# A change to a kernel

A Trainium2 kernel in raw Bass. Each change is traced through the code before it is run; then its result is given, and at the end why.

## The inputs

From the reference program:

~~~python
D_MODEL = 1024
BATCH = 1
SEQ = 1024
DEPTH = 1
DEC_BATCH = 8
DEC_SEQ = 4
PAST_LEN = 8192
PAGE_SIZE = 128
D_CONV = D_MODEL // 2
D_POOL = D_MODEL - D_CONV
D_MIX = D_CONV + D_POOL
CONV_WIDTH = 31
CONV_CTX = CONV_WIDTH - 1
CONV_HEADS = 8
POOL_WINDOWS = (2, 4, 8, 16)
N_POOL_GROUPS = len(POOL_WINDOWS)
POOL_GROUP = D_POOL // N_POOL_GROUPS
POOL_CTX = max(POOL_WINDOWS) - 1
N_MEM = 256
X_HEADS = 4
X_HEAD_DIM = D_MODEL // X_HEADS
D_FF = 4 * D_MODEL
LN_EPS = 1e-5
DN_ALPHA = (2.0 * DEPTH) ** 0.25
DN_BETA = (8.0 * DEPTH) ** -0.25
kernel_name = "hybrid_conv_pool_xattn_decoder_step"
_drawn_inputs = setup_inputs
def setup_inputs(seed: int = 0) -> dict:
    key = jax.random.key(seed)
    ks = iter(jax.random.split(key, 40))
    nrm = lambda shape, scale: jax.random.normal(next(ks), shape, jnp.float32) * scale
    d_in = 2 * D_CONV + D_POOL
    return {
        "x_prompt": nrm((BATCH, SEQ, D_MODEL), 1.0),
        "x_sample": nrm((DEC_BATCH, DEC_SEQ, D_MODEL), 1.0),
        "mem_prompt": nrm((BATCH, N_MEM, D_MODEL), 1.0),
        "cache_mem_k": nrm((DEPTH, DEC_BATCH, N_MEM, X_HEADS, X_HEAD_DIM), 1.0),
        "cache_mem_v": nrm((DEPTH, DEC_BATCH, N_MEM, X_HEADS, X_HEAD_DIM), DN_BETA),
        "state_conv": nrm((DEPTH, DEC_BATCH, CONV_CTX, D_CONV), 0.5),
        "state_pool": nrm((DEPTH, DEC_BATCH, POOL_CTX, D_POOL), 1.0),
        "w_in": nrm((DEPTH, D_MODEL, d_in), D_MODEL ** -0.5),
        "b_in": nrm((DEPTH, d_in), 0.02),
        "conv_w": nrm((DEPTH, CONV_WIDTH, D_CONV), CONV_WIDTH ** -0.5),
        "conv_b": nrm((DEPTH, D_CONV), 0.02),
        "gn_g": 1.0 + nrm((DEPTH, D_CONV), 0.02),
        "gn_b": nrm((DEPTH, D_CONV), 0.02),
        "pool_w": nrm((DEPTH, N_POOL_GROUPS, POOL_GROUP, POOL_GROUP), POOL_GROUP ** -0.5),
        "pool_scale": 1.0 + nrm((DEPTH, D_POOL), 0.1),
        "w_out": nrm((DEPTH, D_MIX, D_MODEL), D_MIX ** -0.5 * DN_BETA),
        "ln1_g": 1.0 + nrm((DEPTH, D_MODEL), 0.02),
        "ln1_b": nrm((DEPTH, D_MODEL), 0.02),
        "xq_w": nrm((DEPTH, D_MODEL, D_MODEL), D_MODEL ** -0.5),
        "xk_w": nrm((DEPTH, D_MODEL, D_MODEL), D_MODEL ** -0.5),
        "xv_w": nrm((DEPTH, D_MODEL, D_MODEL), D_MODEL ** -0.5 * DN_BETA),
        "xo_w": nrm((DEPTH, D_MODEL, D_MODEL), D_MODEL ** -0.5 * DN_BETA),
        "ln2_g": 1.0 + nrm((DEPTH, D_MODEL), 0.02),
        "ln2_b": nrm((DEPTH, D_MODEL), 0.02),
        "w1": nrm((DEPTH, D_MODEL, D_FF), D_MODEL ** -0.5),
        "b1": nrm((DEPTH, D_FF), 0.02),
        "w2": nrm((DEPTH, D_FF, D_MODEL), D_FF ** -0.5 * DN_BETA),
        "b2": nrm((DEPTH, D_MODEL), 0.02),
        "ln3_g": 1.0 + nrm((DEPTH, D_MODEL), 0.02),
        "ln3_b": nrm((DEPTH, D_MODEL), 0.02),
    }
def setup_inputs(seed=0):
    import zlib
    import numpy as np
    out = dict(_drawn_inputs(seed))
    spreads = {}
    factors = {'b_in': 2.689,
     'conv_b': 6.293,
     'gn_g': 21.4,
     'gn_b': 22.128,
     'ln1_g': 2.729,
     'ln1_b': 2.741,
     'ln2_g': 2.706,
     'ln2_b': 2.747,
     'b1': 4.62,
     'b2': 18.826,
     'ln3_g': 7.581,
     'ln3_b': 8.015,
     'pool_scale': 3.84}
    for name, (base, spread) in spreads.items():
        noise = np.random.default_rng([zlib.crc32(name.encode()), seed]).standard_normal(out[name].shape)
        drawn = base * np.exp(spread * noise) if base else spread * noise
        out[name] = __import__('jax').numpy.asarray(drawn.astype(out[name].dtype))
    for name, factor in factors.items():
        out[name] = (out[name] * factor).astype(out[name].dtype)
    return out
~~~

## The kernel

This version passes the check below. Parts that the changes do not touch are left out, as marked.

~~~python
from contextlib import ExitStack
import concourse.bass as bass
from concourse import mybir
P = 128
D = 1024
NB = D // P
TP = 1024
SB, ST = 8, 4
TS = SB * ST
T = TP + TS
D_CONV = 512
CB = D_CONV // P
PB = 4
TAPS = 31
CTX = TAPS - 1
WINDOWS = (2, 4, 8, 16)
PCTX = 15
NMEM = 256
# ... lines 19 to 21 left out
GB = FF // P // FFG
# ... lines 23 to 25 left out
CHUNKS = ((0, 384), (384, 768), (768, 1056))
TILES = tuple(128 * t for t in range(8)) + (T - P,)
NT = len(TILES)
SLAB = NB * P
EXT = TP + CTX
DEXT = ST + CTX
# ... lines 32 to 38 stand in the diff
for _name, _n in (("conv_w", CB * TAPS), ("b_in", 12), ("conv_b", 4), ("gn_g", 4), ("gn_b", 4), ("pool_scale", 4),
                  ("ln1_g", 8), ("ln1_b", 8), ("ln2_g", 8), ("ln2_b", 8), ("ln3_g", 8), ("ln3_b", 8),
                  ("b1", 32), ("b2", 8), ("ramp", 4 * 16), ("eps", 1), ("inv_d", 1), ("half", 2)):
    COLS[_name] = _at
    _at += _n
NPAR = _at
RING = 5
NCONST = 3 * P
SIX = {b: 1 for b in range(6)}
LN_MEAN = {6: 2, 7: 1}
def times(n, banks):
# ... lines 50 to 60 stand in the diff
for _g in range(FFG):
    STAGES += [(f"W1{_g}", *LINEAR), (f"W2{_g}", *LINEAR)]
STAGES += [("C3", LN_MEAN, ()), ("T3", SIX, ())]
FREED, FILLED = {}, {}
_n, _f = {b: 0 for b in range(8)}, {b: 0 for b in range(8)}
for _name, _uses, _silent in STAGES:
    FREED[_name], FILLED[_name] = dict(_n), dict(_f)
# ... lines 68 to 70 left out
def decoder_step(nc, xT, memT, slabs, pool_w, params, consts, conv_state, pool_state, dec_kv,
# ... lines 72 to 78 left out
    O_XH = BASE
    O_XL = O_XH + NB * T * 4
    O_Q = O_XL + NB * T * 4
    O_W = O_Q + NB * BLK * 4
    O_KV = O_W + 6 * SLAB * 4
    O_S = O_KV + 32768
    O_PAR = O_S + 4 * T * 4
    O_CON = O_PAR + -(-NPAR // 8) * 32
    O_SMALL = O_CON + NCONST * 4
    def at(name, shape, dt, offset):
        return nc.alloc_sbuf_tensor_at(name, shape, dt, offset=offset)
    xh = at("x_high", [P, NB, T], f32r, O_XH)
    xl = at("x_low", [P, NB, T], f32r, O_XL)
# ... lines 92 to 99 stand in the diff
    kh = at("k_high", [P, NB, NMEM], f32r, O_KV)
    kl = at("k_low", [P, NB, NMEM], f32r, O_KV + 8192)
    kf = at("k_full", [P, NB, NMEM], f32, O_KV + 8192)
    vh = at("v_high", [P, 2, D], f32r, O_KV + 16384)
    vl = at("v_low", [P, 2, D], f32r, O_KV + 24576)
    vf = at("v_full", [P, 2, D], f32, O_KV + 24576)
    s = at("scratch", [P, 4, T], f32, O_S)
    prob = at("prob", [P, 2, HEADS * NMEM], f32, O_S)
    pth = at("prob_t_high", [P, 2, 4, 2 * P], f32r, O_S + 8192)
    ptl = at("prob_t_low", [P, 2, 4, 2 * P], f32r, O_XH)
    qz = at("dec_q", [P, NB, SB, HEADS * ST], f32, O_XH + 2 * T * 4)
    dkv = at("dec_kv", [P, RING, D], f32, O_XH + 3 * T * 4)
# ... lines 112 to 118 stand in the diff
    par = at("params", [P, NPAR], f32, O_PAR)
    con = at("consts", [P, NCONST], f32, O_CON)
    small = at("small", [P, 80], f32, O_SMALL)
    ones = at("ones", [P, 1], f32, O_SMALL + 320)
    poolw = qf[:, CB - 1, BLK - PB * P:BLK]
    inv128, inv64, ident = con[:, 0:P], con[:, P:2 * P], con[:, 2 * P:3 * P]
    def col(name, i=0, n=1):
        c = COLS[name] + i
        return par[:, c:c + n] if isinstance(c, int) else par[:, bass.ds(c, n)]
    ps = [ctx.enter_context(nc.psum_tensor(f"bank{b}", [P, 512], f32)) for b in range(8)]
    sems = {}
    def sem(name):
        if name not in sems:
            sems[name] = ctx.enter_context(nc.semaphore(name))
        return sems[name]
    full = [sem(f"bank_full{b}") for b in range(8)]
    free = [sem(f"bank_free{b}") for b in range(8)]
    split_done, used = sem("split_done"), sem("slab_used")
    class Own:
        def __init__(self, eng, name):
            self.eng, self.sem, self.n = eng, sem(name), 0
        def done(self, ins):
            ins.then_inc(self.sem, 1)
            self.n += 1
            return self.n
        def wait(self, n=None):
            self.eng.wait_ge(self.sem, self.n if n is None else n)
        def link(self, ins):
            self.done(ins)
            self.wait()
    def conv_dec(i):
        return qf[:, i, EXT:EXT + SB * DEXT].rearrange("p (b n) -> p b n", b=SB)
    def pool_dec(g):
        return qf[:, CB + g, PEXT:PEXT + SB * DPEXT].rearrange("p (b n) -> p b n", b=SB)
# ... lines 153 to 156 left out
    def slab_arrived(eng, stage, n, p, c, i, last=2):
        b = 3 * p + c
        if c == last:
            eng.wait_ge(used, n + 1)
        else:
            eng.wait_ge(full[b], FILLED[stage][b] + i + 1)
        return b
# ... lines 164 to 166 left out
    def _(sp):
        def load(n, p):
            sp.dma_start(raw[:, p, :], slabs[bass.ds(n, 1)].rearrange("a p n -> p (a n)")).then_inc(sem(f"raw_in{p}"), 16)
        load(0, 0)
        load(1, 1)
        with sp.Fori(1, (S_XO + 4) // 2) as i:
            for p in range(2):
                sp.wait_ge(split_done, 2 * i + p - 1)
# ... lines 175 to 180 left out
        with sp.Fori((S_XO + 4) // 2, NSLAB // 2) as i:
            for p in range(2):
                sp.wait_ge(split_done, 2 * i + p - 1)
                load(2 * i + p, p)
        for c, (a, z) in enumerate(CHUNKS):
            sp.wait_ge(sem("x_norm"), NB * (6 + c + 1))
            sp.dma_start(yT[:, :, a:z], xf[:, :, a:z]).then_inc(sem("y_out"), 16)
        sp.wait_ge(sem("y_out"), 48)
        sp.wait_ge(sem("k_out"), 16)
        sp.wait_ge(sem("v_out"), 16)
        sp.wait_ge(sem("conv_out"), 32 * CB)
        for g in range(PB):
            sp.wait_ge(sem(f"pool_out{g}"), 32)
    @block.gpsimd
    def _(pool):
        high_done = sem("high_done")
        one = ones[:].broadcast_to([P, SLAB])
        pool.memset(ones[:], 1.0).then_inc(sem("one_set"), 1)
        pool.wait_ge(sem("one_set"), 1)
        def split(n, p, turn):
            pool.wait_ge(sem(f"raw_in{p}"), 16 * (turn + 1))
            if not (isinstance(n, int) and n < 2):
                pool.wait_ge(used, n - 1)
                pool.sem_inc(sem("slot_turned"), 1)
            pool.tensor_tensor(wh[:, p, :], raw[:, p, :], one, ALU.mult).then_inc(high_done, 1)
            pool.wait_ge(high_done, n + 1)
            pool.tensor_tensor(wl[:, p, :], raw[:, p, :], wh[:, p, :].bitcast(f32), ALU.subtract).then_inc(split_done, 1)
        def splits(lo, hi):
            with pool.Fori(lo // 2, hi // 2) as i:
                for p in range(2):
                    split(2 * i + p, p, i)
# ... lines 212 to 241 stand in the diff
            for c, (a, z) in enumerate(CHUNKS):
                for j in range(NB):
                    pool.wait_ge(sem("x_norm_high"), NB * (3 * (n - 1) + c) + j + 1)
                    pool.tensor_tensor(xl[:, j, a:z], xf[:, j, a:z], xh[:, j, a:z].bitcast(f32), ALU.subtract)\
# ... lines 246 to 248 left out
        pool.wait_ge(used, S_XQ + 8)
# ... lines 250 to 263 left out
    def _(pe):
        def take(b, n):
            if not (isinstance(n, int) and n == 0):
                pe.wait_ge(free[b], n)
        def product(out, w_high, w_low, x_high, x_low, first, last):
            pe.matmul(out, w_high, x_high, start=first, stop=False)
            pe.matmul(out, w_high, x_low, start=False, stop=False)
            return pe.matmul(out, w_low, x_high, start=False, stop=last)
        def slab_chunk(stage, p, c, i, parts, a, z, ready, signal):
            b = 3 * p + c
            take(b, FREED[stage][b] + i)
            for k in range(NB):
# ... lines 276 to 279 left out
                last = product(ps[b][:, 0:z - a], wh[:, p, w], wl[:, p, w], high, low, k == 0, k == NB - 1)
            last.then_inc(signal, 1)
        def slab(stage, n, p, i, parts, chunks=CHUNKS, ready=None, after=None):
            pe.wait_ge(split_done, n + 1)
# ... lines 284 to 287 left out
        def pair_by_chunks(stage, n0, ready):
            for c, (a, z) in enumerate(CHUNKS):
                for p in range(2):
                    if c == 0:
                        pe.wait_ge(split_done, n0 + p + 1)
# ... lines 293 to 297 left out
        def x_parts(k, a, z):
# ... lines 299 to 301 left out
        def mem_parts(k, a, z):
            return mem[:, 0, k, a:z], mem[:, 1, k, a:z]
        def pairs(stage, n0, lo, hi, parts, chunks=CHUNKS, ready=None):
            with pe.Fori(lo, hi) as i:
                for p in range(2):
                    slab(stage, n0 + 2 * i + p, p, i, parts, chunks, ready)
# ... lines 308 to 340 stand in the diff
            for c, (a, z) in enumerate(CHUNKS):
                b = 3 * (g % 2) + c
                take(b, FREED["PM"][b] + g // 2)
                w = poolw[:, g * P:(g + 1) * P]
                zp = min(z, TP)
                last = pe.matmul(ps[b][:, 0:zp - a], w, qf[:, CB + g, PCTX + a:PCTX + zp], start=True, stop=True)
                if z > TP:
                    last = pe.matmul(ps[b][:, zp - a:z - a], w, pool_dec(g)[:, :, PCTX:DPEXT], start=True, stop=True)
                last.then_inc(full[b], 1)
        def half_slab(stage, n, p, turn, k0, after=None):
            pe.wait_ge(split_done, n + 1)
            for m in range(2):
                for c, (a, z) in enumerate(CHUNKS):
                    b = 3 * m + c
                    take(b, FREED[stage][b] + turn)
                    for k in range(4):
                        w = slice((m * 4 + k) * P, (m * 4 + k + 1) * P)
                        last = product(ps[b][:, 0:z - a], wh[:, p, w], wl[:, p, w], *q_parts(k0 + k, a, z), k == 0, k == 3)
# ... lines 359 to 391 stand in the diff
                b = 6 + c % 2
                take(b, FREED[f"C{n}"][b] + c // 2)
                pe.matmul(ps[b][:, 0:z - a], inv128, xf[:, 0, a:z], start=True, stop=True).then_inc(full[b], 1)
        def ln_stats(n, c):
            a, z = CHUNKS[c]
            src = s3 if n == 3 else s
# ... lines 398 to 401 left out
            pe.matmul(ps[c][:, 0:z - a], inv64, xf[:, NB - 1, a:z], start=False, stop=True).then_inc(full[c], 1)
# ... lines 403 to 405 left out
            pe.matmul(ps[3 + c][:, 0:z - a], inv64, src[:, 3, a:z], start=False, stop=True).then_inc(full[3 + c], 1)
        pe.wait_ge(sem("mix_low"), PB + CB)
# ... lines 408 to 413 left out
        def x_normed(n):
            def ready(c, k):
# ... lines 416 to 419 left out
        def scores(t):
            for h in range(HEADS):
# ... lines 422 to 425 left out
                for k in range(2):
                    f = 2 * h + k
                    tok = slice(t * P, (t + 1) * P)
                    last = product(ps[b][:, o:o + NMEM], q[:, f, 0, tok], q[:, f, 1, tok], kh[:, f, :], kl[:, f, :],
# ... lines 430 to 432 left out
        def prob_transposes(i, hh):
            for t in range(2):
# ... lines 435 to 437 left out
                for j in range(4):
                    m = (4 * hh + j) * P
                    last = pe.transpose(ps[b][:, j * P:(j + 1) * P], prob[:, t, m:m + P], ident)
# ... lines 441 to 455 left out
        pe.wait_ge(sem("kv_low"), 2)
# ... lines 457 to 467 left out
        ROWS = HEADS * ST
# ... lines 469 to 499 left out
        def dec_pick(n):
            pe.wait_ge(sem("dec_o"), 2 * (n + 1))
            for f in range(NB):
                h = f // 2
                last = pe.matmul(ps[2][:, f * TS + n * ST:f * TS + (n + 1) * ST], dout[:, n % 2, f * P:(f + 1) * P],
# ... lines 505 to 524 left out
        for g in range(FFG):
            n0 = S_FF + g * 2 * GB
# ... lines 527 to 539 left out
            else:
                ln_pivot(3)
                pairs(f"W2{g}", n0 + GB, 1, 3, q_parts)
                last_pair(f"W2{g}", n0 + GB + 6, q_parts, 3)
    @block.scalar
    def _(act):
# ... lines 546 to 571 stand in the diff
                act.wait_ge(sem("u_done"), 2 * i)
            for c, (a, z) in enumerate(CHUNKS):
                b = slab_arrived(act, "A", S_A + 2 * i, 0, c, i)
                act.activation(s[:, 3, a:z], ps[b][:, 0:z - a], ACT.Identity, bias=col("b_in", i)).then_inc(free[b], 1)
            for c, (a, z) in enumerate(CHUNKS):
                b = slab_arrived(act, "A", S_A + 2 * i + 1, 1, c, i)
                act.activation(s[:, 2, a:z], ps[b][:, 0:z - a], ACT.Sigmoid, bias=col("b_in", CB + i)).then_inc(free[b], 1)
            act.wait_ge(sem("u_done"), 2 * (i + 1))
            act.dma_start(conv_p[:, i], qf[:, i, EXT - CTX:EXT]).then_inc(sem("conv_out"), 16)
            act.wait_ge(sem("conv_state_in"), 16 * CB)
            act.dma_start(conv_s[:, i], conv_dec(i)[:, :, ST:DEXT]).then_inc(sem("conv_out"), 16)
        def keep_conv(i):
            act.wait_ge(sem("conv_done"), i + 1)
# ... lines 585 to 595 stand in the diff
                    if z > TP:
                        own.done(ins)
                        ins = act.activation(pool_dec(g)[:, :, PCTX:DPEXT], by_request(ps[b][:, zp - a:z - a]),
                                             ACT.Identity, bias=col("b_in", 2 * CB + g))
# ... lines 600 to 629 stand in the diff
            act.wait_ge(full[banks[2]], FILLED["PM"][banks[2]] + g // 2 + 1)
            for c, (a, z) in enumerate(CHUNKS):
                b = banks[c]
                act.wait_ge(full[b], FILLED["PM"][b] + g // 2 + 1)
                act.activation(qf[:, CB + g, T + a:T + z], ps[b][:, 0:z - a], ACT.Copy, scale=col("pool_scale", g))\
                    .then_inc(free[b], 1)
            for b in banks:
                act.wait_ge(free[b], FREED["PM"][b] + g // 2 + 1)
            act.copy(q[:, CB + g, 0, :], qf[:, CB + g, T:2 * T]).then_inc(sem("mix_high"), 1)
        keep_conv(3)
# ... lines 640 to 664 stand in the diff
            act.copy(q[:, i, 0, :], qf[:, i, T:2 * T]).then_inc(sem("mix_high"), 1)
        def ln(n, scr):
            for c, (a, z) in enumerate(CHUNKS):
                b = 6 + c % 2
                act.wait_ge(full[b], FILLED[f"C{n}"][b] + c // 2 + 1)
                act.copy(scr[:, 2, a:z], ps[b][:, 0:z - a]).then_inc(free[b], 1)
            for j in range(NB - 1):
# ... lines 672 to 674 left out
                act.activation(scr[:, 3, :], xf[:, j, :], ACT.Square).then_inc(sem("ln_sq"), 1)
            act.wait_ge(sem("ln_sq_used"), (NB - 1) * n)
            def square(c):
                a, z = CHUNKS[c]
                act.wait_ge(sem("ln_d7"), 3 * (n - 1) + c + 1)
                act.activation(scr[:, 3, a:z], xf[:, NB - 1, a:z], ACT.Square).then_inc(sem("ln_sq7"), 1)
            def mean_square(c):
                a, z = CHUNKS[c]
                act.wait_ge(full[c], FILLED[f"T{n}"][c] + 1)
                act.activation(scr[:, 0, a:z], ps[c][:, 0:z - a], ACT.Square).then_inc(sem("ln_mean_sq"), 1)
            def std(c):
                a, z = CHUNKS[c]
                act.wait_ge(sem("ln_var"), 3 * (n - 1) + c + 1)
                act.activation(scr[:, 2, a:z], scr[:, 2, a:z], ACT.Sqrt, bias=col("eps")).then_inc(sem("ln_std"), 1)
            def affine(c, half):
                a, z = CHUNKS[c]
                act.wait_ge(sem("ln_scaled"), 2 * (3 * (n - 1) + c) + half + 1)
                for j in range(4 * half, 4 * half + 5):
                    if j < 4 * half + 4:
                        act.activation(xf[:, j, a:z], xf[:, j, a:z], ACT.Identity, scale=col(f"ln{n}_g", j),
                                       bias=col(f"ln{n}_b", j)).then_inc(sem("x_norm"), 1)
# ... lines 696 to 772 left out
        for n in range(SB):
            act.wait_ge(sem("dec_max"), n + 1)
            act.activation(dprob[:, n, :], ps[n % 4][0:R, 0:NMEM], ACT.Exp, bias=small[0:R, 48 + n:49 + n], scale=SCALE,
                           accum_out=small[0:R, 56 + n:57 + n]).then_inc(free[n % 4], 1)
# ... lines 777 to 784 left out
        act.copy(q[:, :, 0, TP:T], ps[2][:, 0:NMEM].rearrange("p (f n) -> p f n", n=TS)).then_inc(sem("o_high"), 1)
        ln(2, s)
        for g in range(FFG):
            stage, n0 = f"W1{g}", S_FF + g * 2 * GB
            for i in range(GB // 2):
                for p in range(2):
                    j = 2 * i + p
                    for c, (a, z) in enumerate(CHUNKS):
                        done = 24 * g + 3 * j + c
                        b = slab_arrived(act, stage, n0 + j, p, c, i)
                        if done >= 6:
                            act.wait_ge(sem("square"), done - 5)
                        act.activation(relu[:, p, a:z], ps[b][:, 0:z - a], ACT.Relu, bias=col("b1", GB * g + j))\
                            .then_inc(free[b], 1)
                        act.wait_ge(sem("square"), done + 1)
                        act.copy(q[:, j, 0, a:z], qf[:, j, T + a:T + z]).then_inc(sem("hidden_high"), 1)
        ln(3, s3)
    @block.vector
# ... lines 803 to 817 stand in the diff
            out = s[:, i % 2, 0:TP]
            if lo == 0:
                dve.wait_ge(sem("u_done"), 2 * (i + 1))
                if i >= 2:
                    dve.wait_ge(sem("conv_kept"), i - 1)
                own.link(ts(out, qf[:, i, 0:TP], col("conv_w", TAPS * i), col("conv_b", i), ALU.mult, ALU.add))
            for k in range(max(lo, 1), hi):
                own.link(stt(out, qf[:, i, k:k + TP], col("conv_w", TAPS * i + k), out, ALU.mult, ALU.add))
            if hi == TAPS:
                dve.wait_ge(sem("conv_state_in"), 16 * CB)
                w = col("conv_w", TAPS * i, TAPS).unsqueeze(1).broadcast_to([P, SB, TAPS])
                tmp = qf[:, i, EXT + SB * DEXT:EXT + SB * DEXT + SB * TAPS].rearrange("p (b n) -> p b n", b=SB)
                dst = by_request(s[:, i % 2, TP:T])
                for t in range(ST):
                    own.link(tt(tmp, conv_dec(i)[:, :, t:t + TAPS], w, ALU.mult))
                    own.link(dve.tensor_reduce(dst[:, :, t:t + 1], tmp, AX, ALU.add))
# ... lines 834 to 841 stand in the diff
            base = CB + g
            while w < WINDOWS[g]:
                j = 2 + (w.bit_length() - 1) % 2
                n, nd = n - w, nd - w
                nxt = s[:, j, 0:n]
                o = 1200 + 160 * (j - 2)
                ndec = qf[:, base, o:o + SB * nd].rearrange("p (b n) -> p b n", b=SB)
                tt(nxt, cur[:, w:w + n], cur[:, 0:n], ALU.add).then_inc(own.sem, 1)
                tt(ndec, cdec[:, :, w:w + nd], cdec[:, :, 0:nd], ALU.add).then_inc(own.sem, 1)
                own.n += 2
                own.wait()
                cur, cdec, w = nxt, ndec, 2 * w
            wn = WINDOWS[g]
            tok = qf[:, base, PCTX:PEXT]
            lead = PCTX - (wn - 1)
            head = small[:, 64:80]
            own.link(tt(head, cur[:, lead:lead + 16], col("ramp", 16 * g, 16), ALU.mult))
            own.link(tt(head, head, tok[:, 0:16], ALU.subtract))
            own.link(stt(tok, cur[:, lead:lead + TP], 1.0 / wn, tok, ALU.mult, ALU.subtract))
            own.link(dve.tensor_copy(tok[:, 0:16], head))
# ... lines 862 to 886 stand in the diff
                b = 3 * m + c
                if b == 5:
                    dve.wait_ge(used, S_E1 + turn + 1)
# ... lines 890 to 918 stand in the diff
                for b, uses in LN_MEAN.items():
                    dve.wait_ge(free[b], FREED[f"C{n}"][b] + uses)
            tt(xf[:, j, :], xf[:, j, :], scr[:, 2, :], ALU.subtract).then_inc(sem("ln_d"), 1)
            dve.wait_ge(sem("ln_d"), k)
# ... lines 923 to 927 left out
            own.wait()
            if j == 0:
                ins = dve.tensor_copy(scr[:, 1, :], scr[:, 3, :])
            else:
                ins = tt(scr[:, 1, :], scr[:, 1, :], scr[:, 3, :], ALU.add)
            ins.then_inc(sem("ln_sq_used"), 1)
            dve.wait_ge(sem("ln_sq_used"), k)
        def ln_last(n, scr, join):
            i0 = 3 * (n - 1)
            def pivoted(c):
                a, z = CHUNKS[c]
                join(c, a, z)
                tt(xf[:, NB - 1, a:z], xf[:, NB - 1, a:z], scr[:, 2, a:z], ALU.subtract).then_inc(sem("ln_d7"), 1)
            def variance(c):
                a, z = CHUNKS[c]
                dve.wait_ge(full[3 + c], FILLED[f"T{n}"][3 + c] + 1)
# ... lines 944 to 948 left out
            def centre(c):
                a, z = CHUNKS[c]
                dve.wait_ge(full[c], FILLED[f"T{n}"][c] + 1)
                for h in range(2):
                    x4 = xf[:, 4 * h:4 * h + 4, a:z]
                    ins = tt(x4, x4, over_blocks(ps[c][:, 0:z - a], 4), ALU.subtract)
# ... lines 955 to 1098 left out
        for g in range(FFG):
            n0 = S_FF + g * 2 * GB
            for j in range(GB):
                p = j % 2
                for c, (a, z) in enumerate(CHUNKS):
                    done = 24 * g + 3 * j + c
# ... lines 1105 to 1124 left out
def kernel(x_prompt, x_sample, mem_prompt, cache_mem_k, cache_mem_v, state_conv, state_pool,
# ... lines 1126 to 1134 left out
    def blocks(w, k=NB):
        w = np.asarray(w)
        return w.reshape(k, P, -1, P).transpose(2, 1, 0, 3).reshape(-1, P, k * P)
# ... lines 1138 to 1140 left out
    win = blocks(w_in[0])
    order = [n for i in range(CB) for n in (i, CB + i)]
    ff = []
    up, down = blocks(w1[0]), np.asarray(w2[0]).reshape(FFG, D, D)
    for g in range(FFG):
# ... lines 1146 to 1152 stand in the diff
        cols.append(np.asarray(v[0]).reshape(-1, P).T)
    ramp = np.array([[1.0 / min(t + 1, w) for t in range(16)] for w in WINDOWS], np.float32).reshape(1, -1)
    fixed = [np.repeat(ramp, P, 0), np.full((P, 1), EPS, np.float32), np.full((P, 1), 1.0 / D, np.float32),
             np.repeat(np.eye(2, dtype=np.float32) / 64, 64, 0)]
    params = np.concatenate(cols + fixed, axis=1)
    consts = np.concatenate([np.full((P, P), 1.0 / P, np.float32),
# ... lines 1159 to 1189 left out
~~~

## The check

Each version is built for the chip and then run in the instruction-level simulator with its race detector on. The run must end, and the outputs must be finite and agree with the reference within bounds. A version can fail by a data race, a semaphore race, a deadlock, NaN or inf, wrong values, a read of memory that it has not written, or a refusal by the build. The simulator fills memory that was never written with NaN and refuses most reads of bytes that still belong to an earlier tile.

## Change 1, to the kernel above

~~~diff
--- before.py
+++ after.py
@@ -32,7 +32,7 @@
 PEXT = TP + PCTX
 DPEXT = ST + PCTX
 BLK = 2 * T
-S_K, S_A, S_P0, S_V, S_P2, S_E1, S_E2, S_XQ, S_XO, S_FF = 0, 8, 16, 18, 26, 28, 32, 36, 44, 52
+S_A, S_P, S_K, S_V, S_E1, S_E2, S_XQ, S_XO, S_FF = 0, 8, 12, 20, 28, 32, 36, 44, 52
 NSLAB = S_FF + FFG * 2 * GB
 COLS = {}
 _at = 0
@@ -50,11 +50,10 @@
     return {b: n * k for b, k in banks.items()}
 LINEAR = (times(4, SIX), (2, 5))
 ONE_BANK = ({0: 4, 3: 4}, (0, 3))
-ONE_PAIR = (SIX, (2, 5))
 HALVES = (times(4, SIX), (5,))
-STAGES = [("K", *ONE_BANK), ("A", *LINEAR), ("P0", *ONE_PAIR), ("V", {0: 4, 3: 4}, (3,)), ("P2", *ONE_PAIR),
-          ("PM", times(2, SIX), ()), ("E1", *HALVES), ("GM", times(2, SIX), ()), ("GS", {6: 1}, ()),
-          ("GT", times(2, SIX), ()), ("E2", *HALVES), ("C1", LN_MEAN, ()), ("T1", SIX, ()),
+STAGES = [("A", *LINEAR), ("P", times(2, SIX), (2, 5)), ("K", *ONE_BANK), ("V", {0: 1, 1: 1, 3: 1, 4: 1}, (3, 4)),
+          ("PM", times(2, SIX), ()), ("E1", *HALVES), ("GM", {6: 6, 7: 6}, ()), ("GV", {6: 6, 7: 6}, ()),
+          ("E2", *HALVES), ("C1", LN_MEAN, ()), ("T1", SIX, ()),
           ("XQ", *LINEAR), ("ATT", {0: 4, 1: 4, 2: 4, 3: 4, 4: 8, 5: 8, 6: 8, 7: 8}, ()),
           ("DEC", {0: 6, 1: 6, 2: 3, 3: 2, 4: 4, 5: 4, 6: 4, 7: 4}, tuple(range(8))), ("XO", *LINEAR), ("C2", LN_MEAN, ()),
           ("T2", SIX, ())]
@@ -92,8 +91,8 @@
     xf = at("x_full", [P, NB, T], f32, O_XL)
     q = at("mix", [P, NB, 2, T], f32r, O_Q)
     qf = at("mix_full", [P, NB, BLK], f32, O_Q)
-    mem = at("mem", [P, 2, NB, NMEM], f32r, O_Q + 6 * BLK * 4)
-    memf = at("mem_full", [P, 2, NB, NMEM], f32, O_Q + 6 * BLK * 4)
+    mem = at("mem", [P, 2, NB, NMEM], f32r, O_KV + 16384)
+    memf = at("mem_full", [P, 2, NB, NMEM], f32, O_KV + 16384)
     raw = at("w_raw", [P, 2, SLAB], f32, O_W)
     wh = at("w_high", [P, 2, SLAB], f32r, O_W + 2 * SLAB * 4)
     wl = at("w_low", [P, 2, SLAB], f32r, O_W + 4 * SLAB * 4)
@@ -112,7 +111,6 @@
     dprob = at("dec_prob", [HEADS * ST, SB, NMEM], f32, O_S)
     dpt = at("dec_prob_t", [P, SB, 2, HEADS * ST], f32, O_S + 8192)
     dout = at("dec_out", [HEADS * ST, 2, D], f32, O_XH)
-    spread = at("gn_spread", [P, 3, NT, P], f32, O_S)
     acc = at("ffn_sum", [P, NB, T], f32, O_KV)
     relu = at("relu", [P, 2, T], f32, O_KV + NB * T * 4)
     s3 = at("ln3_scratch", [P, 4, T], f32, O_XH)
@@ -212,30 +210,39 @@
         def restore(b):
             pool.tensor_tensor(xf[:, b, :], xh[:, b, :].bitcast(f32), xl[:, b, :].bitcast(f32), ALU.add)\
                 .then_inc(sem("x_restored"), 1)
+        def mix_low(b):
+            pool.tensor_tensor(q[:, b, 1, :], qf[:, b, T:2 * T], q[:, b, 0, :].bitcast(f32), ALU.subtract)\
+                .then_inc(sem("mix_low"), 1)
         split(0, 0, 0)
         split(1, 1, 0)
         pool.memset(qf[:, 0:CB, 0:CTX], 0.0).then_inc(sem("pad_done"), 1)
-        pool.memset(qf[:, CB:CB + 2, 0:PCTX], 0.0).then_inc(sem("pad_done"), 1)
-        splits(2, 10)
+        pool.memset(qf[:, CB:NB, 0:PCTX], 0.0).then_inc(sem("pad_done"), 1)
         for i in range(CB):
-            split(10 + 2 * i, 0, 5 + i)
+            split(2 + 2 * i, 0, 1 + i)
             for b in range(6):
                 pool.wait_ge(free[b], FREED["A"][b] + i + 1)
             pool.tensor_tensor(qf[:, i, CTX:EXT], s[:, 3, 0:TP], s[:, 2, 0:TP], ALU.mult).then_inc(sem("u_done"), 1)
             pool.tensor_tensor(conv_dec(i)[:, :, CTX:DEXT], by_request(s[:, 3, TP:T]), by_request(s[:, 2, TP:T]),
                                ALU.mult).then_inc(sem("u_done"), 1)
-            split(11 + 2 * i, 1, 5 + i)
-        splits(18, 28)
-        pool.memset(qf[:, CB + 2:CB + 4, 0:PCTX], 0.0).then_inc(sem("pad_done"), 1)
-        pool.wait_ge(used, S_E1)
-        restore(0)
-        restore(1)
-        split(28, 0, 14)
-        split(29, 1, 14)
-        for b in range(2, NB):
+            split(3 + 2 * i, 1, 1 + i)
+        splits(10, 12)
+        with pool.Fori(S_K // 2, S_E1 // 2) as i:
+            for p in range(2):
+                pool.wait_ge(high_done, 2 * i + p + 1)
+                pool.sem_inc(sem("slot_turned"), 1)
+                pool.tensor_tensor(wl[:, p, :], raw[:, p, :], wh[:, p, :].bitcast(f32), ALU.subtract).then_inc(split_done, 1)
+        splits(28, 30)
+        for g in range(PB):
+            pool.wait_ge(sem("mix_high"), g + 1)
+            mix_low(CB + g)
+        for b in range(4):
             restore(b)
-        splits(30, 36)
-        pool.wait_ge(sem("gn_d"), 3 * CB)
+        split(30, 0, 15)
+        for b in range(4, NB):
+            restore(b)
+        split(31, 1, 15)
+        splits(32, 36)
+        pool.wait_ge(sem("gn_n"), CB)
         pool.memset(inv64, 1.0 / D).then_inc(sem("inv_d_set"), 1)
         splits(36, 38)
         def ln_low(n):
@@ -308,33 +315,32 @@
         def first_pair(stage, n0, parts, chunks=CHUNKS, ready=None):
             for p in range(2):
                 slab(stage, n0 + p, p, 0, parts, chunks, ready if p == 0 else None)
+        def x_ready(c, k):
+            if k % 4 == 0:
+                pe.wait_ge(sem("x_low"), 2 * c + k // 4 + 1)
+        first_pair("A", S_A, x_parts, ready=x_ready)
+        pairs("A", S_A, 1, 4, x_parts)
+        pairs("P", S_P, 0, 2, x_parts)
         MEM = ((0, NMEM),)
         pe.wait_ge(sem("mem_low"), 1)
-        first_pair("K", S_K, mem_parts, MEM)
-        pairs("K", S_K, 1, 4, mem_parts, MEM)
-        def x_ready(c, k):
-            if c == 0:
-                pe.wait_ge(sem("x_low"), k + 1)
-        first_pair("A", S_A, x_parts, ready=x_ready)
-        pairs("A", S_A, 1, 4, x_parts)
-        first_pair("P0", S_P0, x_parts)
-        with pe.Fori(0, 4) as i:
+        pairs("K", S_K, 0, 4, mem_parts, MEM)
+        for i in range(4):
             for p in range(2):
                 pe.wait_ge(split_done, S_V + 2 * i + p + 1)
                 for mt in range(2):
-                    b = 3 * mt
-                    if p == 0:
-                        take(b, FREED["V"][b] + i)
+                    b = 3 * mt + i // 2
+                    if p == 0 and i % 2 == 0:
+                        take(b, FREED["V"][b])
                     m = slice(mt * P, (mt + 1) * P)
+                    o = (i % 2) * 256
                     for k in range(4):
                         w = slice(k * 256, (k + 1) * 256)
-                        last = product(ps[b][:, 0:256], mem[:, 0, 4 * p + k, m], mem[:, 1, 4 * p + k, m],
+                        last = product(ps[b][:, o:o + 256], mem[:, 0, 4 * p + k, m], mem[:, 1, 4 * p + k, m],
                                        wh[:, p, w], wl[:, p, w], p == 0 and k == 0, p == 1 and k == 3)
                     if mt == 1:
                         last.then_inc(used, 1)
-                    elif p == 1:
+                    elif p == 1 and i % 2 == 1:
                         last.then_inc(full[b], 1)
-        first_pair("P2", S_P2, x_parts)
         pe.wait_ge(sem("pool_w_in"), 16)
         for g in range(PB):
             pe.wait_ge(sem("delta_done"), 2 * (g + 1))
@@ -359,33 +365,23 @@
                     last.then_inc(used if b == 5 else full[b], 1)
                     if after and m == 1:
                         after(c)
+        def gn_sums(stage, i, src):
+            for c, (a, z) in enumerate(CHUNKS):
+                u = 3 * i + c
+                b = 6 + u % 2
+                take(b, FREED[stage][b] + u // 2)
+                pe.matmul(ps[b][:, 0:z - a], inv64, src(a, z), start=True, stop=True).then_inc(full[b], 1)
         pe.wait_ge(sem("mix_low"), PB)
-        with pe.Fori(0, 2) as i:
-            for p in range(2):
-                half_slab("E1", S_E1 + 2 * i + p, p, 2 * i + p, CB)
-        def spread_back(stage, bank, i, c, tiles):
-            take(bank, FREED[stage][bank] + i)
-            for t in range(3 * c, min(3 * c + 3, NT)):
-                o = TILES[t] - CHUNKS[c][0]
-                last = pe.transpose(ps[bank][:, o:o + P], tiles[:, t, :], ident)
-            last.then_inc(full[bank], 1)
+        half_slab("E1", S_E1, 0, 0, CB)
         for i in range(CB):
             pe.wait_ge(sem("conv_kept"), i + 1)
-            for c, (a, z) in enumerate(CHUNKS):
-                b = 3 * (i % 2) + c
-                take(b, FREED["GM"][b] + i // 2)
-                pe.matmul(ps[b][:, 0:z - a], inv64, qf[:, i, a:z], start=True, stop=True).then_inc(full[b], 1)
-        take(6, FREED["GS"][6])
+            gn_sums("GM", i, lambda a, z: qf[:, i, a:z])
+        half_slab("E1", S_E1 + 1, 1, 1, CB)
         for i in range(CB):
             pe.wait_ge(sem("gn_sq"), i + 1)
-            for t, t0 in enumerate(TILES):
-                o = (i * NT + t) * 2
-                last = pe.matmul(ps[6][:, o:o + 2], qf[:, i, T + t0:T + t0 + P], col("half", 0, 2), start=True, stop=True)
-        last.then_inc(full[6], 1)
-        for i in range(CB):
-            pe.wait_ge(sem("gn_spread"), i + 1)
-            for c in range(3):
-                spread_back("GT", 3 * (i % 2) + c, i // 2, c, spread[:, i % 3])
+            gn_sums("GV", i, lambda a, z: qf[:, i, T + a:T + z])
+        half_slab("E1", S_E1 + 2, 0, 2, CB)
+        half_slab("E1", S_E1 + 3, 1, 3, CB)
         def ln_pivot(n):
             pe.wait_ge(sem("ln_y"), n)
             for c, (a, z) in enumerate(CHUNKS):
@@ -546,26 +542,24 @@
         own = Own(act, "act_own")
         def load(out, in_, name):
             act.dma_start(out, in_).then_inc(sem(name), 16)
+        for c, (a, z) in enumerate(CHUNKS):
+            for h in range(2):
+                load(xf[:, 4 * h:4 * h + 4, a:z], xT[:, 4 * h:4 * h + 4, a:z], f"x_in{c}{h}")
+            if c == 0:
+                load(par[:], params, "const_in")
+                load(con[:], consts, "const_in")
         load(memf[:, 1], memT, "mem_in")
-        load(par[:], params, "const_in")
-        load(con[:], consts, "const_in")
-        for b in range(NB):
-            load(xf[:, b, :], xT[:, b, :], f"x_in{b}")
         for i in range(CB):
             load(conv_dec(i)[:, :, 0:CTX], conv_state[:, i], "conv_state_in")
-        for g in range(2):
+        for g in range(PB):
             load(pool_dec(g)[:, :, 0:PCTX], pool_state[:, g], "pool_state_in")
         load(poolw, pool_w, "pool_w_in")
+        for c, (a, z) in enumerate(CHUNKS):
+            for h in range(2):
+                act.wait_ge(sem(f"x_in{c}{h}"), 16)
+                act.copy(xh[:, 4 * h:4 * h + 4, a:z], xf[:, 4 * h:4 * h + 4, a:z]).then_inc(sem("x_high"), 1)
         act.wait_ge(sem("mem_in"), 16)
         act.copy(mem[:, 0], memf[:, 1]).then_inc(sem("mem_high"), 1)
-        for j in range(NB):
-            b = slab_arrived(act, "K", S_K + j, j % 2, 0, j // 2, last=0)
-            act.copy(kf[:, j, :], ps[b][:, 0:NMEM]).then_inc(sem("k_full"), 1)
-            act.copy(kh[:, j, :], ps[b][:, 0:NMEM]).then_inc(free[b], 1)
-            act.wait_ge(sem(f"x_in{j}"), 16)
-            act.copy(xh[:, j, :], xf[:, j, :]).then_inc(sem("x_high"), 1)
-        act.wait_ge(sem("k_full"), NB)
-        act.dma_start(kT, kf[:]).then_inc(sem("k_out"), 16)
         act.wait_ge(sem("const_in"), 32)
         for i in range(CB):
             if i >= 1:
@@ -585,11 +579,11 @@
             if i == 0:
                 act.wait_ge(sem("conv_out"), 16 * 2 * CB)
             act.copy(qf[:, i, 0:T], s[:, i % 2, :]).then_inc(sem("conv_kept"), 1)
-        def pool_inputs(stage, n0, g0):
-            for p in range(2):
-                g = g0 + p
+        def pool_inputs(g):
+            p, turn = g % 2, g // 2
+            if True:
                 for c, (a, z) in enumerate(CHUNKS):
-                    b = slab_arrived(act, stage, n0 + p, p, c, 0)
+                    b = slab_arrived(act, "P", S_P + g, p, c, turn)
                     zp = min(z, TP)
                     ins = act.activation(qf[:, CB + g, PCTX + a:PCTX + zp], ps[b][:, 0:zp - a], ACT.Identity,
                                          bias=col("b_in", 2 * CB + g))
@@ -600,30 +594,43 @@
                     ins.then_inc(free[b], 1)
                     if z > TP:
                         own.wait()
-                        act.wait_ge(free[b], FREED[stage][b] + 1)
-                act.wait_ge(free[3 * p], FREED[stage][3 * p] + 1)
-                act.wait_ge(free[3 * p + 1], FREED[stage][3 * p + 1] + 1)
-                act.wait_ge(sem("pool_state_in"), 16 * (2 if g < 2 else 4))
+                        act.wait_ge(free[b], FREED["P"][b] + turn + 1)
+                act.wait_ge(free[3 * p], FREED["P"][3 * p] + turn + 1)
+                act.wait_ge(free[3 * p + 1], FREED["P"][3 * p + 1] + turn + 1)
+                act.wait_ge(sem("pool_state_in"), 16 * PB)
                 act.dma_start(pool_p[:, g], qf[:, CB + g, PEXT - PCTX:PEXT]).then_inc(sem(f"pool_out{g}"), 16)
                 act.dma_start(pool_s[:, g], pool_dec(g)[:, :, ST:DPEXT]).then_inc(sem(f"pool_out{g}"), 16)
+        def slab_high(n):
+            p = n % 2
+            act.wait_ge(sem(f"raw_in{p}"), 16 * (n // 2 + 1))
+            act.wait_ge(used, n - 1)
+            act.copy(wh[:, p, :], raw[:, p, :]).then_inc(sem("high_done"), 1)
         keep_conv(0)
-        pool_inputs("P0", S_P0, 0)
+        for g in range(PB - 1):
+            pool_inputs(g)
+        slab_high(S_K)
+        pool_inputs(PB - 1)
+        slab_high(S_K + 1)
         keep_conv(1)
-        for i in range(4):
-            for mt in range(2):
-                b = 3 * mt
-                if mt == 0:
-                    act.wait_ge(full[b], FILLED["V"][b] + i + 1)
-                else:
-                    act.wait_ge(used, S_V + 2 * i + 2)
-                w = slice(i * 256, (i + 1) * 256)
-                act.copy(vf[:, mt, w], ps[b][:, 0:256]).then_inc(sem("v_full"), 1)
-                act.copy(vh[:, mt, w], ps[b][:, 0:256]).then_inc(free[b], 1)
-        act.wait_ge(sem("v_full"), NB)
+        for j in range(NB):
+            slab_high(S_K + 2 + j)
+            b = slab_arrived(act, "K", S_K + j, j % 2, 0, j // 2, last=0)
+            act.copy(kf[:, j, :], ps[b][:, 0:NMEM]).then_inc(sem("k_full"), 1)
+            act.copy(kh[:, j, :], ps[b][:, 0:NMEM]).then_inc(free[b], 1)
+        act.wait_ge(sem("k_full"), NB)
+        act.dma_start(kT, kf[:]).then_inc(sem("k_out"), 16)
+        for n in range(S_V + 2, S_E1):
+            slab_high(n)
+        act.wait_ge(used, S_E1)
+        for b in (0, 1, 3, 4):
+            mt, i = divmod(b, 3)
+            if mt == 0:
+                act.wait_ge(full[b], FILLED["V"][b] + 1)
+            w = slice(i * 512, (i + 1) * 512)
+            act.copy(vf[:, mt, w], ps[b][:]).then_inc(sem("v_full"), 1)
+            act.copy(vh[:, mt, w], ps[b][:]).then_inc(free[b], 1)
+        act.wait_ge(sem("v_full"), 4)
         act.dma_start(v_out, vf[:]).then_inc(sem("v_out"), 16)
-        for g in range(2, PB):
-            load(pool_dec(g)[:, :, 0:PCTX], pool_state[:, g], "pool_state_in")
-        pool_inputs("P2", S_P2, 2)
         keep_conv(2)
         for g in range(PB):
             banks = [3 * (g % 2) + c for c in range(3)]
@@ -640,25 +647,14 @@
         for i in range(CB):
             act.wait_ge(sem("gn_d"), 3 * (i + 1))
             act.activation(qf[:, i, T:2 * T], qf[:, i, 0:T], ACT.Square).then_inc(sem("gn_sq"), 1)
-        act.wait_ge(full[6], FILLED["GS"][6] + 1)
-        act.activation(small[:, 0:72], ps[6][:, 0:72], ACT.Sqrt, bias=col("eps")).then_inc(free[6], 1)
-        act.wait_ge(sem("gn_rstd"), 1)
         for i in range(CB):
-            if i == 3:
-                act.wait_ge(full[2], FILLED["GT"][2] + 1)
-            src = small[:, 18 * i:18 * (i + 1)].rearrange("p (t g) -> p t g", g=2)
-            for g in range(2):
-                ins = act.copy(spread[:, i % 3, :, 64 * g:64 * (g + 1)],
-                               src[:, :, g:g + 1].broadcast_to([P, NT, 64]))
-                if g == 0:
-                    own.done(ins)
-                else:
-                    own.wait()
-                    ins.then_inc(sem("gn_spread_half"), 1)
-                    act.wait_ge(sem("gn_spread_half"), i + 1)
-                    act.sem_inc(sem("gn_spread"), 1)
+            for c, (a, z) in enumerate(CHUNKS):
+                u = 3 * i + c
+                b = 6 + u % 2
+                act.wait_ge(full[b], FILLED["GV"][b] + u // 2 + 1)
+                act.activation(s[:, i, a:z], ps[b][:, 0:z - a], ACT.Sqrt, bias=col("eps")).then_inc(free[b], 1)
         for i in range(CB):
-            act.wait_ge(sem("gn_n"), 3 * (i + 1))
+            act.wait_ge(sem("gn_n"), i + 1)
             act.activation(qf[:, i, T:2 * T], qf[:, i, 0:T], ACT.Silu, scale=col("gn_g", i), bias=col("gn_b", i))\
                 .then_inc(sem("gn_out"), 1)
             act.wait_ge(sem("gn_out"), i + 1)
@@ -803,15 +799,13 @@
     def _(dve):
         own = Own(dve, "dve_own")
         stt, tt, ts = dve.scalar_tensor_tensor, dve.tensor_tensor, dve.tensor_scalar
+        for c, (a, z) in enumerate(CHUNKS):
+            for h in range(2):
+                dve.wait_ge(sem("x_high"), 2 * c + h + 1)
+                f = slice(4 * h, 4 * h + 4)
+                tt(xl[:, f, a:z], xf[:, f, a:z], xh[:, f, a:z].bitcast(f32), ALU.subtract).then_inc(sem("x_low"), 1)
         dve.wait_ge(sem("mem_high"), 1)
         tt(mem[:, 1], memf[:, 1], mem[:, 0].bitcast(f32), ALU.subtract).then_inc(sem("mem_low"), 1)
-        for j in range(NB):
-            dve.wait_ge(sem("x_high"), j + 1)
-            tt(xl[:, j, :], xf[:, j, :], xh[:, j, :].bitcast(f32), ALU.subtract).then_inc(sem("x_low"), 1)
-        dve.wait_ge(sem("k_out"), 16)
-        dve.wait_ge(free[0], 4)
-        dve.wait_ge(free[3], 4)
-        tt(kl[:], kf[:], kh[:].bitcast(f32), ALU.subtract).then_inc(sem("kv_low"), 1)
         dve.wait_ge(sem("const_in"), 32)
         dve.wait_ge(sem("pad_done"), 2)
         def conv(i, lo=0, hi=TAPS):
@@ -834,8 +828,6 @@
                 ts(s[:, i % 2, TP:T], s[:, i % 2, TP:T], col("conv_b", i), None, ALU.add).then_inc(sem("conv_done"), 1)
         def window(g):
             dve.wait_ge(sem("pool_out%d" % g), 32)
-            if g >= 2:
-                dve.wait_ge(sem("pad_done"), 3)
             src, sdec = qf[:, CB + g, 0:PEXT], pool_dec(g)
             n, nd, w = PEXT, DPEXT, 1
             cur, cdec = src, sdec
@@ -862,25 +854,7 @@
             dve.sem_inc(sem("delta_done"), 1)
             stt(sdec[:, :, PCTX:DPEXT], cdec[:, :, lead:lead + ST], 1.0 / wn, sdec[:, :, PCTX:DPEXT],
                 ALU.mult, ALU.subtract).then_inc(sem("delta_done"), 1)
-        conv(0)
-        conv(1)
-        window(0)
-        window(1)
-        conv(2)
-        dve.wait_ge(sem("v_out"), 16)
-        dve.wait_ge(free[0], FREED["V"][0] + 4)
-        dve.wait_ge(free[3], FREED["V"][3] + 4)
-        tt(vl[:], vf[:], vh[:].bitcast(f32), ALU.subtract).then_inc(sem("kv_low"), 1)
-        window(2)
-        window(3)
-        for g in range(PB):
-            dve.wait_ge(sem("mix_high"), g + 1)
-            tt(q[:, CB + g, 1, :], qf[:, CB + g, T:2 * T], q[:, CB + g, 0, :].bitcast(f32), ALU.subtract)\
-                .then_inc(sem("mix_low"), 1)
-        e1 = Own(dve, "e1_sum")
-        for j in range(NB):
-            lo = 4 * j
-            conv(3, lo, min(lo + 4, TAPS))
+        def e1_join(j):
             dve.wait_ge(sem("x_restored"), j + 1)
             m, turn = j % 2, j // 2
             for c, (a, z) in enumerate(CHUNKS):
@@ -890,29 +864,43 @@
                 else:
                     dve.wait_ge(full[b], FILLED["E1"][b] + turn + 1)
                 stt(xf[:, j, a:z], xf[:, j, a:z], ALPHA, ps[b][:, 0:z - a], ALU.mult, ALU.add).then_inc(free[b], 1)
+        conv(0)
+        conv(1)
+        conv(2)
+        for g in range(PB):
+            window(g)
+        conv(3)
+        e1_join(0)
+        e1_join(1)
         for i in range(CB):
             for c, (a, z) in enumerate(CHUNKS):
-                b = 3 * (i % 2) + c
-                dve.wait_ge(full[b], FILLED["GM"][b] + i // 2 + 1)
+                u = 3 * i + c
+                b = 6 + u % 2
+                dve.wait_ge(full[b], FILLED["GM"][b] + u // 2 + 1)
                 tt(qf[:, i, a:z], qf[:, i, a:z], ps[b][:, 0:z - a], ALU.subtract).then_inc(free[b], 1)
+                dve.wait_ge(free[b], FREED["GM"][b] + u // 2 + 1)
+                dve.sem_inc(sem("gn_d"), 1)
+        e1_join(2)
+        e1_join(3)
+        for i in range(CB):
             for c in range(3):
-                b = 3 * (i % 2) + c
-                dve.wait_ge(free[b], FREED["GM"][b] + i // 2 + 1)
-                dve.sem_inc(sem("gn_d"), 1)
-        dve.wait_ge(free[6], FREED["GS"][6] + 1)
-        dve.reciprocal(small[:, 0:72], small[:, 0:72]).then_inc(sem("gn_rstd"), 1)
-        for i in range(CB):
-            for c, (a, z) in enumerate(CHUNKS):
-                b = 3 * (i % 2) + c
-                dve.wait_ge(full[b], FILLED["GT"][b] + i // 2 + 1)
-                tt(qf[:, i, a:z], qf[:, i, a:z], ps[b][:, 0:z - a], ALU.mult).then_inc(free[b], 1)
-            for c in range(3):
-                b = 3 * (i % 2) + c
-                dve.wait_ge(free[b], FREED["GT"][b] + i // 2 + 1)
-                dve.sem_inc(sem("gn_n"), 1)
+                u = 3 * i + c
+                dve.wait_ge(free[6 + u % 2], FREED["GV"][6 + u % 2] + u // 2 + 1)
+            own.link(dve.reciprocal(s[:, i, :], s[:, i, :]))
+            tt(qf[:, i, 0:T], qf[:, i, 0:T], s[:, i, :], ALU.mult).then_inc(sem("gn_n"), 1)
+        e1_join(4)
+        e1_join(5)
         for i in range(CB):
             dve.wait_ge(sem("mix_high"), PB + i + 1)
             tt(q[:, i, 1, :], qf[:, i, T:2 * T], q[:, i, 0, :].bitcast(f32), ALU.subtract).then_inc(sem("mix_low"), 1)
+        e1_join(6)
+        e1_join(7)
+        dve.wait_ge(sem("k_out"), 16)
+        tt(kl[:], kf[:], kh[:].bitcast(f32), ALU.subtract).then_inc(sem("kv_low"), 1)
+        dve.wait_ge(sem("v_out"), 16)
+        for b in (0, 1, 3, 4):
+            dve.wait_ge(free[b], FREED["V"][b] + 1)
+        tt(vl[:], vf[:], vh[:].bitcast(f32), ALU.subtract).then_inc(sem("kv_low"), 1)
         def ln_block(n, scr, j):
             k = (NB - 1) * (n - 1) + j + 1
             if j == 0:
@@ -1146,7 +1134,7 @@
         ff += [up[g * GB:(g + 1) * GB], blocks(down[g])]
     wo = np.asarray(w_out[0])
     wv = np.asarray(xv_w[0]).reshape(2, 4, P, 4, 256).transpose(3, 0, 2, 1, 4).reshape(NB, P, SLAB)
-    slabs = np.concatenate([blocks(xk_w[0]), win[order], win[8:10], wv, win[10:12],
+    slabs = np.concatenate([win[order], win[8:12], blocks(xk_w[0]), wv,
                             paired(wo[D_CONV:]), paired(wo[:D_CONV]), blocks(xq_w[0]), blocks(xo_w[0])] + ff)
     cols = [np.asarray(conv_w[0]).reshape(TAPS, CB, P).transpose(2, 1, 0).reshape(P, -1)]
     for v in (b_in, conv_b, gn_g, gn_b, pool_scale, ln1_g, ln1_b, ln2_g, ln2_b, ln3_g, ln3_b, b1, b2):
~~~

### Trace

1. The hunks, in order.
- Constants: slab order becomes A 0–7, P 8–11, K 12–19, V 20–27, E1 28–31. STAGES is rewritten: P uses banks 0–5 twice, V uses banks 0, 1, 3, 4 once, GM and GV use banks 6 and 7.
- `mem`/`memf` move from O_Q to O_KV+16384; `spread` goes.
- Pool: one pad memset covers four pool blocks; `mix_low` and restores are re-ordered; for slabs 12–27 only `wl` is made here, and `wh` comes from the scalar engine.
- PE: A, P, K, V; V packs two 256-column groups per bank; new `gn_sums`; E1 is interleaved with GM and GV.
- Scalar: loads split by chunk and half; `pool_inputs(g)`; new `slab_high(n)`, which increments `high_done`; group-norm square root in `s`.
- Vector: x split by chunk; `e1_join`; reciprocal in `s`; `kl`/`vl` last.
- Host: slab concatenation in the new order.

2. Host order and STAGES. `win[order], win[8:12], blocks(xk_w), wv` gives 8+4+8+8 = 28, matching S_E1. P increments each bank twice, and GM has 4×3 = 12 uses, six per bank. The counts agree.

3. Does `mem` collide with V? It covers O_KV+16384 to +32768, the bytes of `vh` and `vl`. The scalar engine writes V only after `act.wait_ge(used, S_E1)`, that is used ≥ 28, when slab 27 and every PE read of `mem` has finished. K occupies the lower 16384 bytes. This closes.

4. V packing. For i = 0, `start` on p=0,k=0 clears the bits of bank 0; the group ends at p=1,k=3. For i = 1 the start clears bits again and writes columns 256–511. The first group is closed, and the Trainium skill's PSUM page says a first matmul clears bits, not data, so columns 0–255 survive. `full[0]` rises once at i=1, as FILLED counts. Banks 3 and 4 signal through `used`. Sound.

5. Removed waits before `kl`. `free[0]`, `free[3]` ≥ 4 go, and `k_out` alone does not cover the last `kh` copy. PE's `take(b, FREED["V"][b])` on banks 0 and 3 waits on those copies' increments, and Vector later waits on PE for E1. The order holds transitively.

6. x load and split. Six DMAs each have their own semaphore; the scalar engine copies `xh`, Vector writes `xl` in place over `xf`. PE waits `2 * c + k // 4 + 1`: c=0,k=0 gives 1, c=2,k=4 gives 6. The call site of `ready` is left out, but (c, k) matches the signature used before.

7. E1 with group norm, checked for a cycle. Slab 28 needs four `mix_low` and banks 0–5. Joins 0 and 1 need `x_restored` 2; Pool restores 0–3 before `split(30)`, which needs used ≥ 29, slab 28 alone. GM uses banks 6/7, drained by Vector after those joins. Slab 29 refills banks 0–5, joins 2 and 3 empty them, GV's squares come from the scalar engine after `gn_d`, then slabs 30 and 31 follow. `split(31)` needs used ≥ 30, slab 29. No cycle appears.

8. `mix_low` now has two incrementing engines. Pool's four precede E1 through PE's wait of PB; Vector's four follow `e1_join(5)`, which needs E1. They are ordered. `inv64` is overwritten after `gn_n` ≥ 4, which follows all GV matmuls.

9. `s` as group-norm scratch. Square root writes `s[:, i]` after `gn_d` of all blocks; conv and window reads finished on Vector, and the read of `s[:, 1]` by `keep_conv(3)` is covered through `conv_kept`, which PE waits for before the GM matmuls that `gn_d` follows. Ordered. Window scratch in rows 2 and 3 starts after `pool_out`, past A's `u_done` waits.

10. `high_done` has two incrementing engines too. Pool: `splits(10, 12)` ends with slab 11: wait `raw_in1` ≥ 96, wait used ≥ 10, write `wh[:, 1]`, increment (the 12th), `pool.wait_ge(high_done, 12)`, then read `wh[:, 1]`. Scalar: `slab_high(S_K)`, n = 12, waits `raw_in0` ≥ 112 and used ≥ 11, copies to `wh[:, 0]`, increments (the 13th, if order holds).

11. Is Pool's twelfth increment ordered before the scalar engine's? used ≥ 11 means PE finished slab 10, which needs split_done ≥ 11, slabs 0–10. Load 12 is issued after `split_done` ≥ 2·6+0−1 = 11, again slabs 0–10. Before it on the scalar queue stand `keep_conv(0)` and `pool_inputs(0..2)`; the last waits for slab 10 only. A's last `u_done` wait, 8, comes from Pool before slab 9. None reaches Pool's slab 11. `slab_high` for slab 12 sits before `pool_inputs(PB - 1)`, the first scalar wait that needs slab 11.

12. So Pool's slab 11 write may be late while load 12 lands. Then high_done stands at 11, the scalar copy for slab 12 lifts it to 12, and Pool's wait for 12, entered once its slab 11 write has been issued, can be met by that foreign increment while the write is unfinished. The wait no longer identifies its increment.

13. The other boundary. Slabs 13–27 are all scalar increments in order, and Pool waits n+1 for each. At 28, Pool has passed `high_done` ≥ 28, so its own 29th follows. Only 11/12 is open. Scalar n=13 follows `pool_inputs(3)`, used ≥ 12, hence slab 11 done.

14. Weighing. Values, space and deadlock checks hold on the printed lines. The one unordered pair is scalar's increment for slab 12 against Pool's `wait_ge(high_done, 12)`, and a race detector can be expected to report it whatever the actual timing. The read of `wh[:, 1]` it guards would be a secondary data race. The forecast is a semaphore race on `high_done`; the doubt is whether the detector sees it when Pool's increment in fact lands first.

Verdict before the run: it fails with a semaphore race (chance of passing: 27 in 100).

### Result

The version failed with a semaphore race.

~~~text
SemaphoreRace: Activation (I-6808) increments semaphore 136:high_done from 12 to 13 and is not ordered after Pool (I-320)'s wait for it >= 12, which can be met by Pool (I-318) (incremented it to 12) and also by this update: on hardware the wait may pass after either.
~~~

## Why change 1 failed

Another version passed the same check. Against the failing version:

~~~diff
--- before.py
+++ after.py
@@ -33,6 +33,7 @@
 DPEXT = ST + PCTX
 BLK = 2 * T
 S_A, S_P, S_K, S_V, S_E1, S_E2, S_XQ, S_XO, S_FF = 0, 8, 12, 20, 28, 32, 36, 44, 52
+MEM_SLABS = S_E1 - S_K
 NSLAB = S_FF + FFG * 2 * GB
 COLS = {}
 _at = 0
@@ -195,18 +196,18 @@
         one = ones[:].broadcast_to([P, SLAB])
         pool.memset(ones[:], 1.0).then_inc(sem("one_set"), 1)
         pool.wait_ge(sem("one_set"), 1)
-        def split(n, p, turn):
+        def split(n, p, turn, own=0):
             pool.wait_ge(sem(f"raw_in{p}"), 16 * (turn + 1))
             if not (isinstance(n, int) and n < 2):
                 pool.wait_ge(used, n - 1)
                 pool.sem_inc(sem("slot_turned"), 1)
             pool.tensor_tensor(wh[:, p, :], raw[:, p, :], one, ALU.mult).then_inc(high_done, 1)
-            pool.wait_ge(high_done, n + 1)
+            pool.wait_ge(high_done, n + 1 - own)
             pool.tensor_tensor(wl[:, p, :], raw[:, p, :], wh[:, p, :].bitcast(f32), ALU.subtract).then_inc(split_done, 1)
         def splits(lo, hi):
             with pool.Fori(lo // 2, hi // 2) as i:
                 for p in range(2):
-                    split(2 * i + p, p, i)
+                    split(2 * i + p, p, i, MEM_SLABS if lo >= S_E1 else 0)
         def restore(b):
             pool.tensor_tensor(xf[:, b, :], xh[:, b, :].bitcast(f32), xl[:, b, :].bitcast(f32), ALU.add)\
                 .then_inc(sem("x_restored"), 1)
@@ -228,7 +229,7 @@
         splits(10, 12)
         with pool.Fori(S_K // 2, S_E1 // 2) as i:
             for p in range(2):
-                pool.wait_ge(high_done, 2 * i + p + 1)
+                pool.wait_ge(sem("mem_w_high"), 2 * i + p + 1 - S_K)
                 pool.sem_inc(sem("slot_turned"), 1)
                 pool.tensor_tensor(wl[:, p, :], raw[:, p, :], wh[:, p, :].bitcast(f32), ALU.subtract).then_inc(split_done, 1)
         splits(28, 30)
@@ -237,10 +238,10 @@
             mix_low(CB + g)
         for b in range(4):
             restore(b)
-        split(30, 0, 15)
+        split(30, 0, 15, MEM_SLABS)
         for b in range(4, NB):
             restore(b)
-        split(31, 1, 15)
+        split(31, 1, 15, MEM_SLABS)
         splits(32, 36)
         pool.wait_ge(sem("gn_n"), CB)
         pool.memset(inv64, 1.0 / D).then_inc(sem("inv_d_set"), 1)
@@ -604,7 +605,7 @@
             p = n % 2
             act.wait_ge(sem(f"raw_in{p}"), 16 * (n // 2 + 1))
             act.wait_ge(used, n - 1)
-            act.copy(wh[:, p, :], raw[:, p, :]).then_inc(sem("high_done"), 1)
+            act.copy(wh[:, p, :], raw[:, p, :]).then_inc(sem("mem_w_high"), 1)
         keep_conv(0)
         for g in range(PB - 1):
             pool_inputs(g)
~~~

`high_done` gained a second incrementing engine. For slab 11 Pool increments it and then runs `pool.wait_ge(high_done, n + 1)`, a wait for 12. For slab 12 the scalar engine runs `act.copy(wh[:, p, :], raw[:, p, :]).then_inc(sem("high_done"), 1)` after `keep_conv(0)`, `pool_inputs` 0 to 2, `raw_in0` ≥ 112 and `used` ≥ 11. Those show slabs 0 to 10 finished, not slab 11. `slab_high(S_K)` stands before `pool_inputs(PB - 1)`, the first scalar wait that needs slab 11.

In the run Pool (I-318) made 12 and Activation (I-6808) made 13. In the other order the scalar copy makes 12 and the wait passes before Pool's own write has finished. The rule behind the message: a wait for 12 must not be open to an uncounted increment that is ordered neither after it nor after the increments that it counts.

The repair cures this. The scalar engine counts on `mem_w_high`, Pool waits there with `2 * i + p + 1 - S_K`, and `high_done` belongs to Pool alone. Its later waits drop `MEM_SLABS` = 16, so slab 28 waits for 13.

On a chip harm is unclear (not run). The guarded read takes the same partitions that each core wrote. The GPSIMD page warns about a different core's writes.

The trace in hindsight. The forecast was right. Steps 10 to 12 decided it: the twelfth increment is Pool's for slab 11, the thirteenth the scalar engine's, and nothing orders the second after Pool's wait or after Pool's twelfth increment. The message names the same 12 and 13. Step 13's limit also holds: `slab_high(S_K + 1)` follows the wait for slab 11, and Pool passes 28 before making its 29th. Step 14's doubt is settled, since the checker reported the pair although Pool's increment landed first. Step 6 leans on a left-out call site, and step 11 on a left-out load line after a printed wait. The secondary data race on `wh[:, 1]` in steps 12 and 14 was not run; the passing version removes its cause.

To carry over. When part of a producer's work moves to another engine but keeps its counting semaphore, check at each hand-over that the new engine's first increment is ordered after the old engine's last wait on that count, or after the increments which that wait counts.
